# A change to a kernel

A Trainium2 kernel in Tile for eight cores. Each change is traced through the code before it is run; then its result is given, and at the end why.

## The inputs

From the reference program:

~~~python
D_MODEL = 1024
BATCH = 1
SEQ = 1024
DEPTH = 1
CHUNK = 64
N_MEM = 256
MEM_HEADS = 4
MEM_HEAD_DIM = D_MODEL // MEM_HEADS
MIX_WIDTH = D_MODEL
HG_WIDTH = MIX_WIDTH // 2
HG_HEADS = 4
HG_HEAD_DIM = HG_WIDTH // HG_HEADS
SB_WIDTH = MIX_WIDTH - HG_WIDTH
SB_HEADS = 8
SB_HEAD_DIM = SB_WIDTH // SB_HEADS
SB_BLOCK = 128
D_FF = 2816
IN_COLS = 4 * HG_WIDTH + 3 * SB_WIDTH
EPS = 1e-6
kernel_name = "hybrid_hgrn2_stickbreaking_macaron_layer"
_drawn_inputs = setup_float32
def setup_float32(seed: int = 0) -> dict:
    key = jax.random.key(0)
    ks = jax.random.split(key, 24)
    f32 = jnp.float32
    def w(k, shape, fan_in, gain=1.0):
        return (jax.random.normal(k, shape, f32) * (gain * fan_in ** -0.5)).astype(f32)
    def norm_gain(k, shape):
        return (1.0 + 0.02 * jax.random.normal(k, shape, f32)).astype(f32)
    return {
        "x": jax.random.normal(ks[0], (BATCH, SEQ, D_MODEL), f32),
        "mem": jax.random.normal(ks[1], (BATCH, N_MEM, D_MODEL), f32),
        "ffn1_norm": norm_gain(ks[2], (DEPTH, D_MODEL)),
        "ffn1_w_gu": w(ks[3], (DEPTH, D_MODEL, 2 * D_FF), D_MODEL),
        "ffn1_w_down": w(ks[4], (DEPTH, D_FF, D_MODEL), D_FF),
        "mix_norm": norm_gain(ks[5], (DEPTH, D_MODEL)),
        "w_in": w(ks[6], (DEPTH, D_MODEL, IN_COLS), D_MODEL),
        "hg_lb_raw": (0.5 * jax.random.normal(ks[7], (DEPTH + 1, HG_WIDTH), f32)).astype(f32),
        "hg_gnorm": norm_gain(ks[8], (DEPTH, HG_WIDTH)),
        "sb_gnorm": norm_gain(ks[9], (DEPTH, SB_WIDTH)),
        "w_out": w(ks[10], (DEPTH, MIX_WIDTH, D_MODEL), MIX_WIDTH),
        "mem_q_norm": norm_gain(ks[11], (DEPTH, D_MODEL)),
        "mem_kv_norm": norm_gain(ks[12], (DEPTH, D_MODEL)),
        "mem_w_q": w(ks[13], (DEPTH, D_MODEL, D_MODEL), D_MODEL),
        "mem_w_kv": w(ks[14], (DEPTH, D_MODEL, 2 * D_MODEL), D_MODEL),
        "mem_w_o": w(ks[15], (DEPTH, D_MODEL, D_MODEL), D_MODEL),
        "ffn2_norm": norm_gain(ks[16], (DEPTH, D_MODEL)),
        "ffn2_w_gu": w(ks[17], (DEPTH, D_MODEL, 2 * D_FF), D_MODEL),
        "ffn2_w_down": w(ks[18], (DEPTH, D_FF, D_MODEL), D_FF),
        "final_norm": norm_gain(ks[19], (D_MODEL,)),
    }
def setup_float32(seed=0):
    import zlib
    import numpy as np
    out = dict(_drawn_inputs(seed))
    spreads = {}
    factors = {'ffn1_norm': 5.357,
     'mix_norm': 2.816,
     'hg_gnorm': 8.0,
     'sb_gnorm': 14.311,
     'mem_q_norm': 8.0,
     'mem_kv_norm': 8.0,
     'ffn2_norm': 8.0,
     'final_norm': 8.052}
    for name, (base, spread) in spreads.items():
        noise = np.random.default_rng([zlib.crc32(name.encode()), seed]).standard_normal(out[name].shape)
        drawn = base * np.exp(spread * noise) if base else spread * noise
        out[name] = __import__('jax').numpy.asarray(drawn.astype(out[name].dtype))
    for name, factor in factors.items():
        out[name] = (out[name] * factor).astype(out[name].dtype)
    return out
def setup_inputs():
    return {k: jnp.asarray(v).astype(jnp.bfloat16) for k, v in setup_float32(0).items()}
~~~

## The kernel

This version passes the check below. Parts that the changes do not touch are left out, as marked.

~~~python
from concourse import mybir
import concourse.bass as bass
from concourse.masks import make_identity
BF = mybir.dt.bfloat16
F32 = mybir.dt.float32
H = mybir.dt.float16
A = mybir.ActivationFunctionType
ALU = mybir.AluOpType
AX = mybir.AxisListType
ET = mybir.EngineType
ALL = [list(range(8))]
EPS = 1e-6
RC = 63488
R2 = RC + 15872
R3 = R2 + 49152
E0 = 33792
IN_FLIGHT = 4
def input_shard_spec():
    return {"hg_lb_raw": (None, ("core_a", "core_b"))}
def kernel(tc, ins, outs):
    nc = tc.nc
    with (
        tc.sbuf_pool(name="P", bufs=1) as P,
        tc.sbuf_pool(name="R", bufs=1) as R,
        tc.psum_pool(name="PSA", bufs=2) as PSA,
        tc.psum_pool(name="PSM", bufs=4) as PSM,
        tc.psum_pool(name="PST", bufs=2) as PST,
        tc.manual_schedule(engines={ET.Pool, ET.SP, ET.Activation, ET.DVE, ET.PE}),
    ):
        body(tc, nc, ins, outs[0], P, R, PSA, PSM, PST)
def body(tc, nc, ins, out, P, R, PSA, PSM, PST):
    V, S, G, T = nc.vector, nc.scalar, nc.gpsimd, nc.tensor
    pid = nc.sync.partition_id()
    flight = []
    def rt(shape, dt, off, name):
        return R.tile(shape, dt, name=name, offset=off)
    def mm():
        return PSM.tile([128, 512], F32, name="mm")
    def acc():
        return PSA.tile([128, 512], F32, name="acc")
    def trp(dt=H):
        return PST.tile([128, 8, 128], dt, name="tr")
    def load(o, i):
        ins_ = nc.sync.dma_start(out=o, in_=i)
        if len(flight) >= IN_FLIGHT:
            tc.add_manual_dep(ins_.ins, flight[-IN_FLIGHT].ins.name,
                              mybir.DependencyInfo(mybir.DependencyClass.Sync, mybir.DependencyReason.DATA),
                              reason="bounded queue")
        flight.append(ins_)
        return ins_
    def copy(eng, o, i):
        if eng is S:
            S.activation(o, i, A.Copy)
        else:
            eng.tensor_copy(o, i)
    def bc(ap, n):
        return ap.unsqueeze(2).to_broadcast([ap.shape[0], ap.shape[1], n])
    def mid_bc(ap, n, m):
        return ap.unsqueeze(1).to_broadcast([ap.shape[0], n, m])
    def bcast(cc, dst, src, sem, kind="rearrange", pattern="R p S f -> S p R f"):
        cc.remote_dma_broadcast_einops(dst[:], src[:], remote_sem=sem, **{kind: pattern})
    r1 = rt([128, 8, 256], H, RC, "r1")
    r2 = rt([128, 8, 96], H, RC + 4096, "r2")
    qT = rt([64, 8, 128], H, RC + 5632, "qT")
    kT = rt([64, 8, 128], H, RC + 7680, "kT")
    vr = rt([128, 8, 64], H, RC + 9728, "vr")
    fr = rt([128, 8, 128], H, RC + 10752, "fr")
    qr = rt([128, 8, 128], H, RC + 12800, "qr")
    ir = rt([128, 8, 64], H, RC + 14848, "ir")
    kva = P.tile([128, 8, 512], H, name="kva")
    osr = P.tile([128, 8, 64], H, name="osr")
    ohr = P.tile([128, 8, 64], H, name="ohr")
    x3 = ins["x"][0].rearrange("(t p) c -> t p c", p=128)
    xs = [rt([128, 1024], BF, 2048 * t, f"x{t}") for t in range(8)]
    wg1 = rt([128, 8, 704], BF, 32768, "wg1")
    wg1h = wg1[:].bitcast(H)
    wgv = ins["ffn1_w_gu"][0].rearrange("(k p) (two c) -> p k two c", p=128, two=2)
    vrow = P.tile([46, 128], BF, name="vrow")
    load(xs[0][:], x3[0])
    S.dma_start(out=vrow[0:8, :], in_=ins["ffn1_norm"][0].rearrange("(k p) -> k p", p=128))
    S.preload_act_table_set("silu_and_others")
    for i, n in enumerate(("mix_norm", "mem_q_norm", "mem_kv_norm", "ffn2_norm")):
        S.dma_start(out=vrow[8 * i + 8:8 * i + 16, :], in_=ins[n][0].rearrange("(k p) -> k p", p=128))
    S.dma_start(out=vrow[40:44, :], in_=ins["sb_gnorm"][0].rearrange("(k p) -> k p", p=128))
    S.dma_start(out=vrow[44:46, :], in_=ins["hg_lb_raw"][:, :])
    for kh in range(2):
        ks = slice(4 * kh, 4 * kh + 4)
        for two in range(2):
            load(wg1[:, ks, 256 * two:256 * two + 256], wgv[:, ks, two, bass.ds(pid * 256, 256)])
    for t in range(1, 8):
        load(xs[t][:], x3[t])
    for two in range(2):
        load(wg1[:, :, 512 + 96 * two:608 + 96 * two], wgv[:, :, two, bass.ds(pid * 96 + 2048, 96)])
    zer = P.tile([128, 128], BF, name="zer")
    V.memset(zer[:], 0.0)
    warm = P.tile([128, 512], BF, name="hT")
    V.memset(warm[:], 0.0)
    def keep_warm(n):
        ps = acc()
        for _ in range(n):
            T.matmul(ps[:], zer[:], warm[:], start=True, stop=True)
    keep_warm(10)
    ident = P.tile([128, 128], BF, name="ident")
    make_identity(nc, ident[:])
    ident_h = P.tile([128, 128], H, name="ident_h")
    V.tensor_copy(ident_h[:], ident[:])
    onesf = P.tile([128, 128], F32, name="onesf")
    V.memset(onesf[:], 1.0)
    epst = P.tile([128, 1], F32, name="epst")
    V.memset(epst[:], EPS)
    mhalf = P.tile([128, 8], F32, name="mhalf")
    V.memset(mhalf[:], -0.5)
    def pow_rstd(dst):
        V.tensor_scalar(dst, dst, 1.0 / 1024, EPS, op0=ALU.mult, op1=ALU.add)
        G.tensor_tensor(dst, dst, mhalf[:, 0:dst.shape[1]], op=ALU.pow)
    vps = trp(BF)
    T.transpose(vps[:, 0, 0:8], vrow[0:8, :], ident[0:8, 0:8])
    vt0 = P.tile([128, 8], F32, name="vt0")
    V.tensor_copy(vt0[:], vps[:, 0, 0:8])
    cc1 = tc.collective(replica_groups=ALL,
                        shared_outs=[t[:] for t in (r1, r2, kva, fr, qT, kT, vr, qr, ir, ohr, osr)], sems=9)
    with cc1 as cc:
        s_r1, s_r2, s_kv, s_f, s_sb, s_q, s_iv, s_oh, s_os = cc.sems
        ss1 = P.tile([128, 8], F32, name="ss1")
        sqj = P.tile([128, 1024], BF, name="sqj")
        a1 = rt([128, 8, 256], H, 44032, "a1")
        a2 = rt([128, 8, 96], H, 48128, "a2")
        sil = P.tile([128, 512], H, name="sil")
        xT = []
        def prep(t):
            S.activation(sqj[:], xs[t][:], A.Square, accum_out=ss1[:, t:t + 1])
            pow_rstd(ss1[:, t:t + 1])
            xt = rt([128, 8, 128], BF, 16384 + 2048 * t, f"xT{t}")
            ps = trp(BF)
            for k in range(8):
                T.transpose(ps[:, k, :], xs[t][:, k * 128:(k + 1) * 128], ident[:])
            copy(V, xt[:], ps[:])
            xT.append(xt)
        def gate_up(t, a, c0, w):
            ps = mm()
            for k in range(8):
                T.matmul(ps[:, 0:2 * w], xT[t][:, k, :], wg1h[:, k, c0:c0 + 2 * w], start=(k == 0), stop=(k == 7))
            so = (t % 2) * 256
            S.activation(sil[:, so:so + w], ps[:, 0:w], A.Silu, scale=ss1[:, t:t + 1])
            V.scalar_tensor_tensor(a[:, t, :], ps[:, w:2 * w], ss1[:, t:t + 1], sil[:, so:so + w],
                                   op0=ALU.mult, op1=ALU.mult)
# ... lines 147 to 153 left out
        mem = rt([128, 2, 1024], BF, 49664, "mem")
        memh = mem[:].bitcast(H)
        mT = rt([128, 8, 256], H, 53760, "mT")
        wd1 = []
        wdv = ins["ffn1_w_down"][0].rearrange("(n two p) c -> n p two c", p=128, two=2)
        for n in range(11):
# ... lines 160 to 170 left out
            if n == 8:
                xown = P.tile([128, 1024], BF, name="xr0")
                load(xown[:], ins["x"][0][bass.ds(pid * 128, 128), :])
        winv = ins["w_in"][0].rearrange("(k p) c -> p k c", p=128)
        wg_in = {}
        for i, (n, c0) in enumerate((("f", 512), ("sq", 2048), ("sk", 2560), ("q", 0), ("i", 1024), ("sv", 3072), ("g", 1536))):
            w = rt([128, 8, 512], BF, R3 + 8192 * i, f"win_{n}")
            for half in range(4):
                ks = slice(2 * half, 2 * half + 2)
                load(w[:, ks, :], winv[:, ks, c0:c0 + 512])
            wg_in[n] = w
        ssm = P.tile([128, 2], F32, name="ssm")
        for t in range(8):
            if t + 2 < 8:
                prep(t + 2)
            gate_up(t, a1, 0, 256)
            if t == 4:
                trii = P.tile([128, 128], H, name="trii")
                G.memset(trii[:], 1.0)
                G.affine_select(out=trii[:], in_=trii[:], compare_op=ALU.is_ge, fill=0.0, base=0,
                                pattern=[[-1, 128]], channel_multiplier=1)
                mstr = P.tile([128, 128], H, name="mstr")
                G.memset(mstr[:], 1.0)
                G.affine_select(out=mstr[:], in_=mstr[:], compare_op=ALU.is_gt, fill=0.0, base=0,
                                pattern=[[1, 128]], channel_multiplier=-1)
                mincl = P.tile([128, 128], H, name="mincl")
                G.memset(mincl[:], 1.0)
                G.affine_select(out=mincl[:], in_=mincl[:], compare_op=ALU.is_ge, fill=0.0, base=0,
                                pattern=[[1, 128]], channel_multiplier=-1)
                mneg = P.tile([128, 128], BF, name="mneg")
                G.memset(mneg[:], 0.0)
                G.affine_select(out=mneg[:], in_=mneg[:], compare_op=ALU.is_gt, fill=-1e6, base=0,
                                pattern=[[1, 128]], channel_multiplier=-1)
                mpos = P.tile([128, 128], BF, name="mpos")
                G.memset(mpos[:], 0.0)
                G.affine_select(out=mpos[:], in_=mpos[:], compare_op=ALU.is_gt, fill=1e6, base=0,
                                pattern=[[1, 128]], channel_multiplier=-1)
                vps = trp(BF)
                T.transpose(vps[:, 0, 0:46], vrow[:, :], ident[0:46, 0:46])
                vt = P.tile([128, 46], F32, name="vt")
                V.tensor_copy(vt[:], vps[:, 0, 0:46])
            if t == 5:
                for k in range(8):
                    V.tensor_scalar(wg1h[:, k, 512:704], wg1[:, k, 512:704], vt0[:, k:k + 1], None, op0=ALU.mult)
            if t == 6:
                for m in range(2):
                    S.activation(sqj[:], mem[:, m, :], A.Square, accum_out=ssm[:, m:m + 1])
                pow_rstd(ssm[:])
        bcast(cc, r1, a1, s_r1)
        def mem_T(t):
            V.tensor_scalar(memh[:, t, :], mem[:, t, :], ssm[:, t:t + 1], None, op0=ALU.mult)
            ps = trp()
            for k in range(8):
                T.transpose(ps[:, k, :], memh[:, t, k * 128:(k + 1) * 128], ident_h[:])
            V.tensor_tensor(mT[:, :, t * 128:(t + 1) * 128], ps[:], bc(vt[:, 24:32], 128), op=ALU.mult)
        for t in range(3):
            gate_up(t, a2, 512, 96)
            if t < 2:
                mem_T(t)
        kvs = P.tile([128, 512], H, name="kvs")
        ps = mm()
        for k in range(8):
            T.matmul(ps[:, 0:256], wkv[:, k, 0, :], mT[:, k, :], start=(k == 0), stop=(k == 7))
        S.activation(kvs[:, 0:256], ps[:, 0:256], A.Copy)
        for n in range(2):
            ps = mm()
            for k in range(8):
                T.matmul(ps[:, 0:128], mT[:, k, n * 128:(n + 1) * 128], wkv[:, k, 1, :], start=(k == 0), stop=(k == 7))
            S.activation(kvs[:, 256 + n * 128:384 + n * 128], ps[:, 0:128], A.Copy)
        for t in range(3, 8):
            gate_up(t, a2, 512, 96)
        S.preload_act_table_set("natural_log_exp_and_others")
        bcast(cc, r2, a2, s_r2)
        bcast(cc, kva, kvs, s_kv, "repeat", "R p f -> S p R f")
        aT = rt([128, 22, 128], H, 57856, "aT")
        r1f = r1[:].rearrange("p r f -> p (r f)")
        r2f = r2[:].rearrange("p r f -> p (r f)")
        def transposes(dst, src, c0, n, eng):
            ps = trp()
            for c in range(n):
                T.transpose(ps[:, c, :], src[:, c * 128:(c + 1) * 128], ident_h[:])
            copy(eng, dst[:, c0:c0 + n, :], ps[:, 0:n, :])
        y0, y1 = acc(), acc()
        def down(y, h, lo, hi):
            for c in range(lo, hi):
                T.matmul(y[:], aT[:, c, :], wd1[c // 2][:, c % 2, h * 512:(h + 1) * 512],
                         start=(c == 0), stop=(c == 21))
        cc.wait_inc(s_r1, 16, acquire=[r1[:]])
        transposes(aT, r1f[:, 0:1024], 0, 8, V)
        transposes(aT, r1f[:, 1024:2048], 8, 8, S)
        for h, y in ((0, y0), (1, y1)):
            down(y, h, 0, 16)
        cc.wait_inc(s_r2, 16, acquire=[r2[:]])
        transposes(aT, r2f[:, :], 16, 6, V)
        for h, y in ((0, y0), (1, y1)):
            down(y, h, 16, 22)
        ssr = P.tile([128, 16], F32, name="ssr")
        def residual(h, y, scale, xin, xout, col):
            sl = slice(h * 512, (h + 1) * 512)
            V.scalar_tensor_tensor(xout[:, sl], y[:], scale, xin[:, sl], op0=ALU.mult, op1=ALU.add)
            S.activation(sqj[:, sl], xout[:, sl], A.Square, accum_out=ssr[:, col + h:col + h + 1])
        def rstd_of(dst, col, pool):
            V.tensor_tensor(dst, ssr[:, col:col + 1], ssr[:, col + 1:col + 2], op=ALU.add)
            if pool:
                pow_rstd(dst)
            else:
                S.activation(dst, dst, A.Ln, scale=1.0 / 1024, bias=epst[:])
                S.activation(dst, dst, A.Exp, scale=-0.5)
        def residual_T(y0, y1, scale, xin, xout, col, g0):
            hT = P.tile([128, 8, 128], H, name="hT")
            for h, y in ((0, y0), (1, y1)):
                residual(h, y, scale, xin, xout, col)
                ps = trp()
                for c in range(4):
                    T.transpose(ps[:, c, :], xout[:, (4 * h + c) * 128:(4 * h + c + 1) * 128], ident_h[:])
                V.tensor_tensor(hT[:, 4 * h:4 * h + 4, :], ps[:, 0:4, :],
                                bc(vt[:, g0 + 4 * h:g0 + 4 * h + 4], 128), op=ALU.mult)
            return hT
        def col_proj(w, c0, hT, after=None):
            ps = mm()
            psv = ps[:].rearrange("p (h t) -> p h t", h=4)
            for c in range(4):
                for k in range(4):
                    T.matmul(psv[:, c, :], w[:, k, c0 + c * 128:c0 + (c + 1) * 128], hT[:, k, :],
                             start=(c == 0 and k == 0), stop=False, skip_group_check=True)
            for c in range(4):
                for k in range(4, 8):
                    T.matmul(psv[:, c, :], w[:, k, c0 + c * 128:c0 + (c + 1) * 128], hT[:, k, :],
                             start=False, stop=(k == 7), skip_group_check=True)
            return psv
        x1 = P.tile([128, 1024], H, name="xr1")
        h2T = residual_T(y0, y1, 0.5, xown, x1, 0, 8)
        rs2 = P.tile([128, 1], F32, name="rs2")
        rstd_of(rs2[:], 0, True)
        dg = P.tile([128, 128], F32, name="dg")
        V.tensor_scalar(dg[:], ident[:], rs2[:], None, op0=ALU.mult)
        rbf = P.tile([128, 128], F32, name="rbf")
# ... lines 308 to 312 left out
        is_ = rt([128, 8, 64], H, 44032, "is")
        def proj_hg(psv, dst):
            for d in range(2):
                V.tensor_tensor(dst[:].rearrange("p (h d) t -> p h d t", d=2)[:, :, d, :], psv,
                                mid_bc(rbf[:], 4, 128), op=ALU.mult)
        def proj_sb(psv, dst):
            d4 = dst[:].rearrange("d (c h) t -> d c h t", h=2)
            for hh in range(2):
                p0 = slice(64 * hh, 64 * hh + 64)
                V.tensor_tensor(d4[:, :, hh, :], psv[p0], mid_bc(rbf[p0], 4, 128), op=ALU.mult)
        def proj_N(n, dst):
            ps = mm()
            for k in range(8):
                T.matmul(ps[:], h2T[:, k, :], wg_in[n][:, k, :], start=(k == 0), stop=(k == 7))
            S.activation(dst, ps[:], A.Copy, scale=rs2[:])
        pf = col_proj(wg_in["f"], 0, h2T)
        rbp = mm()
        T.matmul(rbp[:, 0:128], onesf[:], dg[:], start=True, stop=True)
        S.activation(rbf[:], rbp[:, 0:128], A.Copy)
        proj_hg(pf, fs)
        bcast(cc, fr, fs, s_f)
        proj_sb(col_proj(wg_in["sq"], 0, h2T), sqs)
        bcast(cc, qT, sqs, s_sb)
        proj_sb(col_proj(wg_in["sk"], 0, h2T), sks)
        bcast(cc, kT, sks, s_sb)
        cc.wait_inc(s_f, 16, acquire=[fr[:]])
        lbw = P.tile([128, 8], F32, name="lbw")
        V.tensor_tensor(lbw[:, 0:1], vt[:, 44:45], vt[:, 45:46], op=ALU.subtract)
        V.tensor_scalar(lbw[:, 1:2], lbw[:, 0:1], 40.0, -40.0, op0=ALU.min, op1=ALU.max)
        e = rt([128, 1024], F32, 18432, "e")
        L1 = rt([128, 1024], F32, 22528, "L1")
        L2 = rt([128, 1024], F32, 26624, "L2")
        B = rt([128, 1024], F32, 30720, "B")
        S.activation(lbw[:, 2:3], lbw[:, 1:2], A.Exp)
        S.activation(lbw[:, 3:4], lbw[:, 2:3], A.Ln, bias=1.0)
        V.tensor_tensor(lbw[:, 4:5], lbw[:, 1:2], lbw[:, 3:4], op=ALU.subtract)
        S.activation(lbw[:, 5:6], lbw[:, 4:5], A.Exp)
        frf = fr[:].rearrange("p r t -> p (r t)")
        qrf = qr[:].rearrange("p r t -> p (r t)")
        V.tensor_scalar(frf, frf, -1.0, 44.0, op0=ALU.mult, op1=ALU.min)
        S.activation(e[:], frf, A.Exp)
        S.activation(L1[:], e[:], A.Ln, bias=1.0)
        S.activation(L2[:], e[:], A.Ln, scale=lbw[:, 5:6], bias=1.0)
        Lk = rt([128, 1024], F32, 53248, "Lk")
        V.scalar_tensor_tensor(Lk[:], frf, lbw[:, 3:4], L1[:], op0=ALU.subtract, op1=ALU.subtract)
        proj_hg(col_proj(wg_in["q"], 0, h2T), qs)
        bcast(cc, qr, qs, s_q)
        proj_N("i", is_[:].rearrange("p s f -> p (s f)"))
        bcast(cc, ir, is_, s_iv)
        proj_N("sv", vs[:].rearrange("p s f -> p (s f)"))
        bcast(cc, vr, vs, s_iv)
        gx = rt([128, 512], H, 57856, "gx")
        proj_N("g", gx[:])
        ghg = rt([128, 512], BF, 58880, "ghg")
        load(ghg[:], ins["hg_gnorm"][0].partition_broadcast(128))
        wout = rt([128, 8, 1024], BF, R2, "wout")
        wmq = rt([128, 8, 1024], BF, R2 + 16384, "wmq")
        wmo = rt([128, 8, 1024], BF, R2 + 32768, "wmo")
        for w, n in ((wout, "w_out"), (wmq, "mem_w_q"), (wmo, "mem_w_o")):
            wvw = ins[n][0].rearrange("(k p) c -> p k c", p=128)
            for q in range(8):
                load(w[:, q, :], wvw[:, q, :])
        wg2 = []
        wg2v = ins["ffn2_w_gu"][0].rearrange("(k p) (two b c) -> p k two b c", p=128, two=2, b=8)
        def load_wg2(b):
            w = rt([128, 2, 8, 352], BF, R3 + 11264 * b if b < 5 else 11264 * (b - 5), f"wg2_{b}")
            for two in range(2):
                for kh in range(2):
                    load(w[:, two, 4 * kh:4 * kh + 4, :], wg2v[:, 4 * kh:4 * kh + 4, two, b, :])
            wg2.append(w)
# ... lines 383 to 388 left out
        D = rt([128, 1024], F32, 26624, "D")
# ... lines 390 to 396 left out
        ww = P.tile([128, 8, 4, 4], F32, name="ww")
        wwh = P.tile([128, 8, 4, 4], BF, name="wwh")
        fsc = P.tile([128, 7, 4], F32, name="fsc")
        fsh = P.tile([128, 7, 4], BF, name="fsh")
        dcy = P.tile([128, 8], F32, name="dcy")
        V.tensor_tensor(ww[:], mids.unsqueeze(3).to_broadcast([128, 8, 4, 4]),
                        mids.unsqueeze(2).to_broadcast([128, 8, 4, 4]), op=ALU.subtract)
        V.tensor_scalar(ww[:], ww[:], 0.0, None, op0=ALU.min)
        V.tensor_tensor(fsc[:], B4[:, 1:8, :, 15], B4[:, 0:7, 3, 15:16].to_broadcast([128, 7, 4]), op=ALU.subtract)
        V.memset(dcy[:, 0:1], 0.0)
        cc.wait_inc(s_sb, 32, acquire=[qT[:], kT[:]])
        off = [0]
        for j in range(8):
            off.append(off[-1] + (8 - j) * 128)
        off.append(off[-1])
        sp = rt([128, 4608], H, 0, "sp")
        sw = rt([128, 4608], H, 9216, "sw")
        qTn = rt([64, 1024], H, 32768, "qTn")
        qTf = qT[:].rearrange("p r t -> p (r t)")
        S.preload_act_table_set("softplus")
        pieces = []
        for j in reversed(range(8)):
            c = 0
            n = (8 - j) * 128
            while c < n:
                w = min(512, n - c)
                pieces.append((j, c, w))
                c += w
        for j, c, w in pieces:
            ps = mm()
            o = off[j] + c
            T.matmul(ps[:, 0:w], kT[:, j, :], qTf[:, j * 128 + c:j * 128 + c + w], start=True, stop=(c > 0),
                     skip_group_check=True)
            if c == 0:
                T.matmul(ps[:, 0:128], ident[:], mneg[:], start=False, stop=True, skip_group_check=True)
            S.activation(sp[:, o:o + w], ps[:, 0:w], A.Softplus, scale=0.125)
            lo = max(c, 128)
            if lo < c + w:
                V.tensor_tensor(sp[:, off[j] + lo:o + w], sp[:, off[j] + lo:o + w],
                                sp[:, off[j + 1] + lo - 128:off[j + 1] + c + w - 128], op=ALU.add)
        V.tensor_scalar(qTn[:], qTf, -0.125, None, op0=ALU.mult)
        S.preload_act_table_set("natural_log_exp_and_others")
        S.activation(wwh[:], ww[:], A.Exp)
        S.activation(Kb[:].rearrange("p c i t -> p (c i t)"), Lk[:], A.Exp)
        S.activation(Eq[:], D[:], A.Exp)
        S.activation(fsh[:], fsc[:], A.Exp)
        S.activation(dcy[:, 1:8], fsc[:, :, 3], A.Exp)
        Qm4 = Qm[:].rearrange("p (c i t) -> p c i t", c=8, i=4)
        Ki = [Kb, None, None, None]
        for i, ko, eng in ((3, 53248, V), (1, 55296, G), (2, 56320, G)):
            ki = rt([128, 8, i + 1, 32], BF, ko, f"ki{i}")
# ... lines 448 to 452 left out
        KdN = rt([128, 8, 128], BF, 18432, "KdN")
# ... lines 454 to 456 left out
        ohs = rt([128, 8, 64], H, 31744, "ohs")
        op_ = acc()
        opv = op_[:].rearrange("p (c v) -> p c v", c=8)
        def hg_state():
            ps = trp(BF)
            for c in range(8):
                T.transpose(ps[:, c, :], Ki[3][:, c, :, :].rearrange("p i t -> p (i t)"), ident[:])
            cc.wait_inc(s_q, 16, acquire=[qr[:]])
            V.tensor_tensor(Qm[:], qrf, Eq[:], op=ALU.mult)
            V.tensor_copy(KdN[:], ps[:])
            V.tensor_tensor(Qi[:, 1:8, :, :].rearrange("p c i t -> p (c i) t"),
                            Qm4[:, 1:8, :, :].rearrange("p c i t -> p (c i) t"),
                            bc(fsh[:].rearrange("p c i -> p (c i)"), 32), op=ALU.mult)
        def hg_kv():
            cc.wait_inc(s_iv, 32, acquire=[ir[:], vr[:]])
            kvp = mm()
            kvp3 = kvp[:].rearrange("p (v c) -> p v c", c=8)
            for c in range(8):
                T.matmul(kvp3[:, :, c], KdN[:, c, :], ir[:, c, :], start=True, stop=True, skip_group_check=True)
            V.tensor_tensor_scan(Sal[:].rearrange("p v c -> p (v c)"), dcb[:].rearrange("p v c -> p (v c)"),
                                 kvp[:], 0.0, op0=ALU.mult, op1=ALU.add)
        def hg_att(g):
            ps = mm()
            psv = ps[:].rearrange("p (c t) -> p c t", c=4)
            T.matmul(ps[:], zer[:], Qm[:, 0:512], start=True, stop=False, skip_group_check=True)
            for cc_ in range(4):
                c = 4 * g + cc_
                for i in range(4):
                    n = 32 * (i + 1)
                    T.matmul(psv[0:n, cc_, 32 * i:32 * i + 32],
                             Ki[i][:, c, 0:i + 1, :].rearrange("p i t -> p (i t)"), Qm4[:, c, i, :],
                             start=False, stop=(cc_ == 3 and i == 3), skip_group_check=True)
            V.tensor_tensor(At[:, 4 * g:4 * g + 4, :], psv, mid_bc(mincl[:], 4, 128), op=ALU.mult)
        def hg_out():
            for c in range(8):
                T.matmul(opv[:, c, :], At[:, c, :], ir[:, c, :], start=True, stop=(c == 0))
                if c:
                    T.matmul(opv[:, c, :], Qi[:, c, :, :].rearrange("p i t -> p (i t)"), Sal[:, :, c - 1],
                             start=False, stop=True)
            V.tensor_copy(ohs[:].rearrange("p c v -> p (c v)"), op_[:])
            bcast(cc, ohr, ohs, s_oh)
        ops = acc()
        def sb_weights(j, c, w):
            ps = mm()
            o = off[j] + c
            T.matmul(ps[:, 0:w], kT[:, j, :], qTn[:, j * 128 + c:j * 128 + c + w], start=True, stop=False,
                     skip_group_check=True)
            if c == 0:
                T.matmul(ps[:, 0:128], ident[:], mpos[:], start=False, stop=False, skip_group_check=True)
            lo = max(c, 128)
            if lo < c + w:
                T.matmul(ps[:, lo - c:w], mstr[:], sp[:, off[j + 1] + lo - 128:off[j + 1] + c + w - 128],
                         start=False, stop=False, skip_group_check=True)
            T.matmul(ps[:, 0:w], trii[:], sp[:, o:o + w], start=False, stop=True, skip_group_check=True)
            S.activation(sw[:, o:o + w], ps[:, 0:w], A.Exp, scale=-1.0)
        def sb_values(j):
            for i in range(j, 8):
                o = off[j] + (i - j) * 128
                T.matmul(ops[:, i * 64:(i + 1) * 64], sw[:, o:o + 128], vr[:, j, :], start=(j == 7), stop=(j == 0),
                         skip_group_check=True)
        hg_steps = {3: hg_state, 5: hg_kv, 6: lambda: hg_att(0), 7: lambda: hg_att(1), 9: hg_out}
        for n, (j, c, w) in enumerate(pieces):
            sb_weights(j, c, w)
            if n in hg_steps:
                hg_steps[n]()
        for j in reversed(range(8)):
            sb_values(j)
        V.tensor_copy(oss[:].rearrange("p c v -> p (c v)"), ops[:])
        bcast(cc, osr, oss, s_os)
        ge = rt([128, 512], F32, 59904, "ge")
        gs = rt([128, 512], H, 61952, "gs")
        V.tensor_scalar(ge[:], gx[:], -1.0, 44.0, op0=ALU.mult, op1=ALU.min)
        S.activation(ge[:], ge[:], A.Exp)
        S.activation(ge[:], ge[:], A.Ln, bias=1.0)
        S.activation(gs[:], ge[:], A.Exp, scale=-1.0)
        V.tensor_tensor(gx[:], gx[:], ghg[:], op=ALU.mult)
        V.tensor_tensor(gx[:], gx[:], gs[:], op=ALU.mult)
        cc.wait_inc(s_kv, 16, acquire=[kva[:]])
        cc.wait_inc(s_oh, 16, acquire=[ohr[:]])
        cc.wait_inc(s_os, 16, acquire=[osr[:]])
    for b in range(5, 8):
        load_wg2(b)
# ... lines 539 to 541 left out
    on = rt([128, 1024], H, E0 + 2048, "on")
    oT = rt([128, 8, 128], H, E0 + 4096, "oT")
    hst = P.tile([128, 12], F32, name="hst")
    def head_norm(src, nh, hd, c0, dst):
        f = src[:].rearrange("p r v -> p (r v)")
        V.tensor_tensor(sqh[:], f, f, op=ALU.mult)
        st = hst[:, c0:c0 + nh]
        V.tensor_reduce(st, sqh[:].rearrange("p (h d) -> p h d", h=nh), AX.X, ALU.add)
        S.activation(st, st, A.Ln, scale=1.0 / hd, bias=epst[:])
        S.activation(st, st, A.Exp, scale=-0.5)
        V.tensor_tensor(dst.rearrange("p (h d) -> p h d", h=nh), f.rearrange("p (h d) -> p h d", h=nh),
                        bc(st, hd), op=ALU.mult)
    y0, y1 = acc(), acc()
    def w_out(lo, hi):
        for h, y in ((0, y0), (1, y1)):
            for c in range(lo, hi):
                T.matmul(y[:], oT[:, c, :], wout[:, c, h * 512:(h + 1) * 512], start=(c == 0), stop=(c == 7))
    head_norm(ohr, 4, 128, 8, on[:, 0:512])
    V.tensor_tensor(on[:, 0:512], on[:, 0:512], gx[:], op=ALU.mult)
    ps = trp()
    for c in range(4):
        T.transpose(ps[:, c, :], on[:, c * 128:(c + 1) * 128], ident_h[:])
    V.tensor_copy(oT[:, 0:4, :], ps[:, 0:4, :])
    w_out(0, 4)
    head_norm(osr, 8, 64, 0, on[:, 512:1024])
    ps = trp()
    for c in range(4):
        T.transpose(ps[:, c, :], on[:, 512 + c * 128:640 + c * 128], ident_h[:])
    V.tensor_tensor(oT[:, 4:8, :], ps[:, 0:4, :], bc(vt[:, 40:44], 128), op=ALU.mult)
    w_out(4, 8)
    x2 = P.tile([128, 1024], H, name="xr0")
    h3T = residual_T(y0, y1, 1.0, x1, x2, 2, 16)
    rs3 = P.tile([128, 1], F32, name="rs3")
    rstd_of(rs3[:], 2, False)
    V.tensor_scalar(rs3[:], rs3[:], 0.0625, None, op0=ALU.mult)
    q2T = rt([128, 8, 128], H, E0 + 6144, "q2T")
    pr = rt([128, 4, 256], H, E0 + 8192, "pr")
    mst = P.tile([128, 12], F32, name="mst")
    pT = rt([128, 8, 128], H, E0 + 10240, "pT")
    o2T = rt([128, 8, 128], H, E0 + 12288, "o2T")
    dgh = P.tile([128, 4, 128], H, name="sil")
    def scores(g):
        ps = mm()
        psv = ps[:].rearrange("p (h n) -> p h n", h=2)
        for hh in range(2):
            for dc in range(2):
                r_ = (2 * g + hh) * 2 + dc
                T.matmul(psv[:, hh, :], q2T[:, r_, :], kva[:, r_, 0:256], start=(dc == 0), stop=(dc == 1))
        mx = mst[:, 2 * g:2 * g + 2]
        V.tensor_reduce(mx, psv, AX.X, ALU.max)
        V.tensor_scalar(mx, mx, rs3[:], -1.0, op0=ALU.mult, op1=ALU.mult)
        for hh in range(2):
            h = 2 * g + hh
            S.activation(pr[:, h, :], psv[:, hh, :], A.Exp, scale=rs3[:], bias=mst[:, h:h + 1],
                         accum_out=mst[:, 4 + h:5 + h])
    def probs_T(g):
        V.reciprocal(mst[:, 8 + 2 * g:10 + 2 * g], mst[:, 4 + 2 * g:6 + 2 * g])
        for hh in range(2):
            h = 2 * g + hh
            V.tensor_scalar(dgh[:, h, :], ident_h[:], mst[:, 8 + h:9 + h], None, op0=ALU.mult)
        ps = mm()
        psv = ps[:].rearrange("p (r t) -> p r t", r=4)
        for hh in range(2):
            h = 2 * g + hh
            for n in range(2):
                T.matmul(psv[:, 2 * hh + n, :], pr[:, h, n * 128:(n + 1) * 128], dgh[:, h, :], start=True, stop=True)
        copy(S if g else V, pT[:, 4 * g:4 * g + 4, :], psv)
    def values(g):
        ps = mm()
        psv = ps[:].rearrange("p (r t) -> p r t", r=4)
        for r4 in range(4):
            r_ = 4 * g + r4
            for n in range(2):
                T.matmul(psv[:, r4, :], kva[:, r_, 256 + n * 128:384 + n * 128], pT[:, (r_ // 2) * 2 + n, :],
                         start=(n == 0), stop=(n == 1))
        copy(S if g else V, o2T[:, 4 * g:4 * g + 4, :], psv)
    copy(V, q2T[:, 0:4, :], col_proj(wmq, 0, h3T))
    psv = col_proj(wmq, 512, h3T)
    scores(0)
    copy(S, q2T[:, 4:8, :], psv)
    scores(1)
    probs_T(0)
    values(0)
    probs_T(1)
    values(1)
    y0, y1 = acc(), acc()
    for lo, hi in ((0, 4), (4, 8)):
        for h, y in ((0, y0), (1, y1)):
            for c in range(lo, hi):
                T.matmul(y[:], o2T[:, c, :], wmo[:, c, h * 512:(h + 1) * 512], start=(c == 0), stop=(c == 7))
    for n in range(11):
        w = rt([128, 2, 1024], BF, R2 + 4096 * n, f"wd2_{n}")
        for two in range(2):
            load(w[:, two, :], wdv2[n][:, two, :])
        wd2.append(w)
    x3_ = P.tile([128, 1024], H, name="xr1")
    h4T = residual_T(y0, y1, 1.0, x2, x3_, 4, 32)
    S.preload_act_table_set("silu_and_others")
    rs4 = P.tile([128, 1], F32, name="rs4")
    rstd_of(rs4[:], 4, True)
    gfin = rt([128, 1024], BF, E0 + 27648, "gfin")
    S.dma_start(out=gfin[:], in_=ins["final_norm"][:].partition_broadcast(128))
    af = rt([128, 2816], H, E0 + 14336, "af")
    sil = P.tile([128, 512], H, name="sil")
# ... lines 646 to 661 left out
    y0, y1 = acc(), acc()
    def down2(y, h, lo, hi):
        for c in range(lo, hi):
            T.matmul(y[:], aT2[:, c, :], wd2[c // 2][:, c % 2, h * 512:(h + 1) * 512],
                     start=(c == 0), stop=(c == 21))
# ... lines 667 to 672 left out
    rs5 = P.tile([128, 1], F32, name="rs5")
    with tc.collective(replica_groups=ALL, shared_outs=[ya0[:], ya1[:]], sems=2) as cc:
# ... lines 675 to 687 left out
        bcast(cc, ya1, u1, s_y1, "repeat", "R p f -> S p R f")
        cc.wait_inc(s_y0, 16, acquire=[ya0[:]])
        cc.wait_inc(s_y1, 16, acquire=[ya1[:]])
    ov = out[0].rearrange("(r p) c -> p r c", p=128)
    for q in range(2):
        nc.sync.dma_start(out=ov[:, 4 * q:4 * q + 4, 512:1024], in_=ya1[:, 4 * q:4 * q + 4, 0:512])
    rsr = P.tile([128, 8], F32, name="rsr")
# ... lines 695 to 700 left out
~~~

## The check

Each version is built for the chip and then run in the instruction-level simulator with its race detector on. The run must end, and the outputs must be finite and agree with the reference within bounds. A version can fail by a data race, a semaphore race, a deadlock, NaN or inf, wrong values, a read of memory that it has not written, or a refusal by the build. The simulator fills memory that was never written with NaN and refuses most reads of bytes that still belong to an earlier tile. Tile gives a tile its slot at its first write; tiles of one tag take their slots in the order in which the code first writes them, while other ready work may be reordered; a deadlock over slots is found when the kernel is built. The race detector takes semaphore waits and drains, with what follows from them, as order. Queue order serves between TensorE's matmuls and transposes, except in the row-tile case below; on another engine it does not order a compute instruction's write after an earlier compute instruction's read, whatever the distance. It also counts as data races, when nothing orders them, two engines on one PSUM bank and 32-partition quadrant, reads included; two matmuls from different row tiles of one tiling mode into one bank and quadrant; and two Pool instructions in which different Q7 cores both read or both write the same 16 partitions, the cores being counted from each operand's start partition. A wait on an engine's compute instruction covers its earlier compute instructions. Most reads of SBUF or PSUM bytes last written under another tensor's name are refused, padding included.

## Change 1, to the kernel above

~~~diff
--- before.py
+++ after.py
@@ -58,11 +58,11 @@
     def mid_bc(ap, n, m):
         return ap.unsqueeze(1).to_broadcast([ap.shape[0], n, m])
     def bcast(cc, dst, src, sem, kind="rearrange", pattern="R p S f -> S p R f"):
-        cc.remote_dma_broadcast_einops(dst[:], src[:], remote_sem=sem, **{kind: pattern})
+        cc.remote_dma_broadcast_einops(dst[0:src.shape[0]], src[:], remote_sem=sem, **{kind: pattern})
     r1 = rt([128, 8, 256], H, RC, "r1")
     r2 = rt([128, 8, 96], H, RC + 4096, "r2")
-    qT = rt([64, 8, 128], H, RC + 5632, "qT")
-    kT = rt([64, 8, 128], H, RC + 7680, "kT")
+    qT = rt([128, 8, 128], H, RC + 5632, "qT")
+    kT = rt([128, 8, 128], H, RC + 7680, "kT")
     vr = rt([128, 8, 64], H, RC + 9728, "vr")
     fr = rt([128, 8, 128], H, RC + 10752, "fr")
     qr = rt([128, 8, 128], H, RC + 12800, "qr")
@@ -70,6 +70,8 @@
     kva = P.tile([128, 8, 512], H, name="kva")
     osr = P.tile([128, 8, 64], H, name="osr")
     ohr = P.tile([128, 8, 64], H, name="ohr")
+    for t_ in (qT, kT):
+        G.memset(t_[64:128, :, :], 0.0)
     x3 = ins["x"][0].rearrange("(t p) c -> t p c", p=128)
     xs = [rt([128, 1024], BF, 2048 * t, f"x{t}") for t in range(8)]
     wg1 = rt([128, 8, 704], BF, 32768, "wg1")
@@ -77,6 +79,7 @@
     wgv = ins["ffn1_w_gu"][0].rearrange("(k p) (two c) -> p k two c", p=128, two=2)
     vrow = P.tile([46, 128], BF, name="vrow")
     load(xs[0][:], x3[0])
+    load(xs[1][:], x3[1])
     S.dma_start(out=vrow[0:8, :], in_=ins["ffn1_norm"][0].rearrange("(k p) -> k p", p=128))
     S.preload_act_table_set("silu_and_others")
     for i, n in enumerate(("mix_norm", "mem_q_norm", "mem_kv_norm", "ffn2_norm")):
@@ -87,7 +90,7 @@
         ks = slice(4 * kh, 4 * kh + 4)
         for two in range(2):
             load(wg1[:, ks, 256 * two:256 * two + 256], wgv[:, ks, two, bass.ds(pid * 256, 256)])
-    for t in range(1, 8):
+    for t in range(2, 8):
         load(xs[t][:], x3[t])
     for two in range(2):
         load(wg1[:, :, 512 + 96 * two:608 + 96 * two], wgv[:, :, two, bass.ds(pid * 96 + 2048, 96)])
@@ -95,11 +98,11 @@
     V.memset(zer[:], 0.0)
     warm = P.tile([128, 512], BF, name="hT")
     V.memset(warm[:], 0.0)
-    def keep_warm(n):
-        ps = acc()
+    def keep_warm(n, rhs):
+        ps = mm()
         for _ in range(n):
-            T.matmul(ps[:], zer[:], warm[:], start=True, stop=True)
-    keep_warm(10)
+            T.matmul(ps[:], zer[:], rhs, start=True, stop=True)
+    keep_warm(10, warm[:])
     ident = P.tile([128, 128], BF, name="ident")
     make_identity(nc, ident[:])
     ident_h = P.tile([128, 128], H, name="ident_h")
@@ -118,7 +121,7 @@
     vt0 = P.tile([128, 8], F32, name="vt0")
     V.tensor_copy(vt0[:], vps[:, 0, 0:8])
     cc1 = tc.collective(replica_groups=ALL,
-                        shared_outs=[t[:] for t in (r1, r2, kva, fr, qT, kT, vr, qr, ir, ohr, osr)], sems=9)
+                        shared_outs=[t[:] for t in (r1, r2, kva, fr, vr, qr, ir, ohr, osr)] + [qT[0:64], kT[0:64]], sems=9)
     with cc1 as cc:
         s_r1, s_r2, s_kv, s_f, s_sb, s_q, s_iv, s_oh, s_os = cc.sems
         ss1 = P.tile([128, 8], F32, name="ss1")
@@ -180,11 +183,17 @@
                 load(w[:, ks, :], winv[:, ks, c0:c0 + 512])
             wg_in[n] = w
         ssm = P.tile([128, 2], F32, name="ssm")
+        def mem_T(t):
+            V.tensor_scalar(memh[:, t, :], mem[:, t, :], ssm[:, t:t + 1], None, op0=ALU.mult)
+            ps = trp()
+            for k in range(8):
+                T.transpose(ps[:, k, :], memh[:, t, k * 128:(k + 1) * 128], ident_h[:])
+            V.tensor_tensor(mT[:, :, t * 128:(t + 1) * 128], ps[:], bc(vt[:, 24:32], 128), op=ALU.mult)
         for t in range(8):
+            gate_up(t, a1, 0, 256)
             if t + 2 < 8:
                 prep(t + 2)
-            gate_up(t, a1, 0, 256)
-            if t == 4:
+            if t == 2:
                 trii = P.tile([128, 128], H, name="trii")
                 G.memset(trii[:], 1.0)
                 G.affine_select(out=trii[:], in_=trii[:], compare_op=ALU.is_ge, fill=0.0, base=0,
@@ -209,24 +218,18 @@
                 T.transpose(vps[:, 0, 0:46], vrow[:, :], ident[0:46, 0:46])
                 vt = P.tile([128, 46], F32, name="vt")
                 V.tensor_copy(vt[:], vps[:, 0, 0:46])
+            if t == 4:
+                for m in range(2):
+                    S.activation(sqj[:], mem[:, m, :], A.Square, accum_out=ssm[:, m:m + 1])
+                pow_rstd(ssm[:])
             if t == 5:
                 for k in range(8):
                     V.tensor_scalar(wg1h[:, k, 512:704], wg1[:, k, 512:704], vt0[:, k:k + 1], None, op0=ALU.mult)
-            if t == 6:
-                for m in range(2):
-                    S.activation(sqj[:], mem[:, m, :], A.Square, accum_out=ssm[:, m:m + 1])
-                pow_rstd(ssm[:])
+            if t >= 6:
+                mem_T(t - 6)
         bcast(cc, r1, a1, s_r1)
-        def mem_T(t):
-            V.tensor_scalar(memh[:, t, :], mem[:, t, :], ssm[:, t:t + 1], None, op0=ALU.mult)
-            ps = trp()
-            for k in range(8):
-                T.transpose(ps[:, k, :], memh[:, t, k * 128:(k + 1) * 128], ident_h[:])
-            V.tensor_tensor(mT[:, :, t * 128:(t + 1) * 128], ps[:], bc(vt[:, 24:32], 128), op=ALU.mult)
         for t in range(3):
             gate_up(t, a2, 512, 96)
-            if t < 2:
-                mem_T(t)
         kvs = P.tile([128, 512], H, name="kvs")
         ps = mm()
         for k in range(8):
@@ -240,6 +243,13 @@
         for t in range(3, 8):
             gate_up(t, a2, 512, 96)
         S.preload_act_table_set("natural_log_exp_and_others")
+        lbw = P.tile([128, 8], F32, name="lbw")
+        V.tensor_tensor(lbw[:, 0:1], vt[:, 44:45], vt[:, 45:46], op=ALU.subtract)
+        V.tensor_scalar(lbw[:, 1:2], lbw[:, 0:1], 40.0, -40.0, op0=ALU.min, op1=ALU.max)
+        S.activation(lbw[:, 2:3], lbw[:, 1:2], A.Exp)
+        S.activation(lbw[:, 3:4], lbw[:, 2:3], A.Ln, bias=1.0)
+        V.tensor_tensor(lbw[:, 4:5], lbw[:, 1:2], lbw[:, 3:4], op=ALU.subtract)
+        S.activation(lbw[:, 5:6], lbw[:, 4:5], A.Exp)
         bcast(cc, r2, a2, s_r2)
         bcast(cc, kva, kvs, s_kv, "repeat", "R p f -> S p R f")
         aT = rt([128, 22, 128], H, 57856, "aT")
@@ -336,17 +346,10 @@
         proj_sb(col_proj(wg_in["sk"], 0, h2T), sks)
         bcast(cc, kT, sks, s_sb)
         cc.wait_inc(s_f, 16, acquire=[fr[:]])
-        lbw = P.tile([128, 8], F32, name="lbw")
-        V.tensor_tensor(lbw[:, 0:1], vt[:, 44:45], vt[:, 45:46], op=ALU.subtract)
-        V.tensor_scalar(lbw[:, 1:2], lbw[:, 0:1], 40.0, -40.0, op0=ALU.min, op1=ALU.max)
         e = rt([128, 1024], F32, 18432, "e")
         L1 = rt([128, 1024], F32, 22528, "L1")
         L2 = rt([128, 1024], F32, 26624, "L2")
         B = rt([128, 1024], F32, 30720, "B")
-        S.activation(lbw[:, 2:3], lbw[:, 1:2], A.Exp)
-        S.activation(lbw[:, 3:4], lbw[:, 2:3], A.Ln, bias=1.0)
-        V.tensor_tensor(lbw[:, 4:5], lbw[:, 1:2], lbw[:, 3:4], op=ALU.subtract)
-        S.activation(lbw[:, 5:6], lbw[:, 4:5], A.Exp)
         frf = fr[:].rearrange("p r t -> p (r t)")
         qrf = qr[:].rearrange("p r t -> p (r t)")
         V.tensor_scalar(frf, frf, -1.0, 44.0, op0=ALU.mult, op1=ALU.min)
@@ -361,8 +364,6 @@
         bcast(cc, ir, is_, s_iv)
         proj_N("sv", vs[:].rearrange("p s f -> p (s f)"))
         bcast(cc, vr, vs, s_iv)
-        gx = rt([128, 512], H, 57856, "gx")
-        proj_N("g", gx[:])
         ghg = rt([128, 512], BF, 58880, "ghg")
         load(ghg[:], ins["hg_gnorm"][0].partition_broadcast(128))
         wout = rt([128, 8, 1024], BF, R2, "wout")
@@ -404,14 +405,14 @@
         V.tensor_scalar(ww[:], ww[:], 0.0, None, op0=ALU.min)
         V.tensor_tensor(fsc[:], B4[:, 1:8, :, 15], B4[:, 0:7, 3, 15:16].to_broadcast([128, 7, 4]), op=ALU.subtract)
         V.memset(dcy[:, 0:1], 0.0)
-        cc.wait_inc(s_sb, 32, acquire=[qT[:], kT[:]])
+        cc.wait_inc(s_sb, 32, acquire=[qT[0:64], kT[0:64]])
         off = [0]
         for j in range(8):
             off.append(off[-1] + (8 - j) * 128)
         off.append(off[-1])
         sp = rt([128, 4608], H, 0, "sp")
         sw = rt([128, 4608], H, 9216, "sw")
-        qTn = rt([64, 1024], H, 32768, "qTn")
+        qTn = rt([128, 1024], H, 32768, "qTn")
         qTf = qT[:].rearrange("p r t -> p (r t)")
         S.preload_act_table_set("softplus")
         pieces = []
@@ -434,6 +435,8 @@
             if lo < c + w:
                 V.tensor_tensor(sp[:, off[j] + lo:o + w], sp[:, off[j] + lo:o + w],
                                 sp[:, off[j + 1] + lo - 128:off[j + 1] + c + w - 128], op=ALU.add)
+        gx = rt([128, 512], H, 57856, "gx")
+        proj_N("g", gx[:])
         V.tensor_scalar(qTn[:], qTf, -0.125, None, op0=ALU.mult)
         S.preload_act_table_set("natural_log_exp_and_others")
         S.activation(wwh[:], ww[:], A.Exp)
@@ -462,8 +465,8 @@
             for c in range(8):
                 T.transpose(ps[:, c, :], Ki[3][:, c, :, :].rearrange("p i t -> p (i t)"), ident[:])
             cc.wait_inc(s_q, 16, acquire=[qr[:]])
+            V.tensor_copy(KdN[:], ps[:])
             V.tensor_tensor(Qm[:], qrf, Eq[:], op=ALU.mult)
-            V.tensor_copy(KdN[:], ps[:])
             V.tensor_tensor(Qi[:, 1:8, :, :].rearrange("p c i t -> p (c i) t"),
                             Qm4[:, 1:8, :, :].rearrange("p c i t -> p (c i) t"),
                             bc(fsh[:].rearrange("p c i -> p (c i)"), 32), op=ALU.mult)
@@ -514,23 +517,29 @@
                 o = off[j] + (i - j) * 128
                 T.matmul(ops[:, i * 64:(i + 1) * 64], sw[:, o:o + 128], vr[:, j, :], start=(j == 7), stop=(j == 0),
                          skip_group_check=True)
+        ge = rt([128, 512], F32, 59904, "ge")
+        gs = rt([128, 512], H, 61952, "gs")
+        V.tensor_scalar(ge[:], gx[:], -1.0, 44.0, op0=ALU.mult, op1=ALU.min)
+        def gate(n):
+            if n == 0:
+                S.activation(ge[:], ge[:], A.Exp)
+            elif n == 1:
+                S.activation(ge[:], ge[:], A.Ln, bias=1.0)
+            else:
+                S.activation(gs[:], ge[:], A.Exp, scale=-1.0)
+                V.tensor_tensor(gx[:], gx[:], ghg[:], op=ALU.mult)
+                V.tensor_tensor(gx[:], gx[:], gs[:], op=ALU.mult)
         hg_steps = {3: hg_state, 5: hg_kv, 6: lambda: hg_att(0), 7: lambda: hg_att(1), 9: hg_out}
         for n, (j, c, w) in enumerate(pieces):
             sb_weights(j, c, w)
             if n in hg_steps:
                 hg_steps[n]()
+            if 6 <= n < 9:
+                gate(n - 6)
         for j in reversed(range(8)):
             sb_values(j)
         V.tensor_copy(oss[:].rearrange("p c v -> p (c v)"), ops[:])
         bcast(cc, osr, oss, s_os)
-        ge = rt([128, 512], F32, 59904, "ge")
-        gs = rt([128, 512], H, 61952, "gs")
-        V.tensor_scalar(ge[:], gx[:], -1.0, 44.0, op0=ALU.mult, op1=ALU.min)
-        S.activation(ge[:], ge[:], A.Exp)
-        S.activation(ge[:], ge[:], A.Ln, bias=1.0)
-        S.activation(gs[:], ge[:], A.Exp, scale=-1.0)
-        V.tensor_tensor(gx[:], gx[:], ghg[:], op=ALU.mult)
-        V.tensor_tensor(gx[:], gx[:], gs[:], op=ALU.mult)
         cc.wait_inc(s_kv, 16, acquire=[kva[:]])
         cc.wait_inc(s_oh, 16, acquire=[ohr[:]])
         cc.wait_inc(s_os, 16, acquire=[osr[:]])
@@ -563,6 +572,7 @@
         T.transpose(ps[:, c, :], on[:, c * 128:(c + 1) * 128], ident_h[:])
     V.tensor_copy(oT[:, 0:4, :], ps[:, 0:4, :])
     w_out(0, 4)
+    keep_warm(8, wout[:, 0, 0:512])
     head_norm(osr, 8, 64, 0, on[:, 512:1024])
     ps = trp()
     for c in range(4):
@@ -580,55 +590,50 @@
     pT = rt([128, 8, 128], H, E0 + 10240, "pT")
     o2T = rt([128, 8, 128], H, E0 + 12288, "o2T")
     dgh = P.tile([128, 4, 128], H, name="sil")
-    def scores(g):
-        ps = mm()
-        psv = ps[:].rearrange("p (h n) -> p h n", h=2)
-        for hh in range(2):
-            for dc in range(2):
-                r_ = (2 * g + hh) * 2 + dc
-                T.matmul(psv[:, hh, :], q2T[:, r_, :], kva[:, r_, 0:256], start=(dc == 0), stop=(dc == 1))
-        mx = mst[:, 2 * g:2 * g + 2]
+    sc_ps = []
+    def scores(h):
+        if h % 2 == 0:
+            sc_ps.append(mm())
+        psv = sc_ps[-1][:].rearrange("p (h n) -> p h n", h=2)[:, h % 2, :]
+        for dc in range(2):
+            T.matmul(psv, q2T[:, 2 * h + dc, :], kva[:, 2 * h + dc, 0:256], start=(dc == 0), stop=(dc == 1))
+        mx = mst[:, h:h + 1]
         V.tensor_reduce(mx, psv, AX.X, ALU.max)
         V.tensor_scalar(mx, mx, rs3[:], -1.0, op0=ALU.mult, op1=ALU.mult)
-        for hh in range(2):
-            h = 2 * g + hh
-            S.activation(pr[:, h, :], psv[:, hh, :], A.Exp, scale=rs3[:], bias=mst[:, h:h + 1],
-                         accum_out=mst[:, 4 + h:5 + h])
-    def probs_T(g):
-        V.reciprocal(mst[:, 8 + 2 * g:10 + 2 * g], mst[:, 4 + 2 * g:6 + 2 * g])
-        for hh in range(2):
-            h = 2 * g + hh
-            V.tensor_scalar(dgh[:, h, :], ident_h[:], mst[:, 8 + h:9 + h], None, op0=ALU.mult)
+        S.activation(pr[:, h, :], psv, A.Exp, scale=rs3[:], bias=mx, accum_out=mst[:, 4 + h:5 + h])
+    def probs_T(h):
+        V.reciprocal(mst[:, 8 + h:9 + h], mst[:, 4 + h:5 + h])
+        V.tensor_scalar(dgh[:, h, :], ident_h[:], mst[:, 8 + h:9 + h], None, op0=ALU.mult)
+        ps = PST.tile([128, 2, 128], F32, name="tr")
+        for n in range(2):
+            T.matmul(ps[:, n, :], pr[:, h, n * 128:(n + 1) * 128], dgh[:, h, :], start=True, stop=True)
+        copy(S if h % 2 else V, pT[:, 2 * h:2 * h + 2, :], ps[:])
+    def values(h):
         ps = mm()
-        psv = ps[:].rearrange("p (r t) -> p r t", r=4)
-        for hh in range(2):
-            h = 2 * g + hh
+        psv = ps[:, 0:256].rearrange("p (r t) -> p r t", r=2)
+        for dc in range(2):
             for n in range(2):
-                T.matmul(psv[:, 2 * hh + n, :], pr[:, h, n * 128:(n + 1) * 128], dgh[:, h, :], start=True, stop=True)
-        copy(S if g else V, pT[:, 4 * g:4 * g + 4, :], psv)
-    def values(g):
-        ps = mm()
-        psv = ps[:].rearrange("p (r t) -> p r t", r=4)
-        for r4 in range(4):
-            r_ = 4 * g + r4
-            for n in range(2):
-                T.matmul(psv[:, r4, :], kva[:, r_, 256 + n * 128:384 + n * 128], pT[:, (r_ // 2) * 2 + n, :],
+                T.matmul(psv[:, dc, :], kva[:, 2 * h + dc, 256 + n * 128:384 + n * 128], pT[:, 2 * h + n, :],
                          start=(n == 0), stop=(n == 1))
-        copy(S if g else V, o2T[:, 4 * g:4 * g + 4, :], psv)
+        copy(V if h % 2 else S, o2T[:, 2 * h:2 * h + 2, :], psv)
+    def mem_out(h):
+        for half, y in ((0, y0), (1, y1)):
+            for c in (2 * h, 2 * h + 1):
+                T.matmul(y[:], o2T[:, c, :], wmo[:, c, half * 512:(half + 1) * 512], start=(c == 0), stop=(c == 7))
+    y0, y1 = acc(), acc()
     copy(V, q2T[:, 0:4, :], col_proj(wmq, 0, h3T))
     psv = col_proj(wmq, 512, h3T)
     scores(0)
-    copy(S, q2T[:, 4:8, :], psv)
     scores(1)
-    probs_T(0)
-    values(0)
-    probs_T(1)
-    values(1)
-    y0, y1 = acc(), acc()
-    for lo, hi in ((0, 4), (4, 8)):
-        for h, y in ((0, y0), (1, y1)):
-            for c in range(lo, hi):
-                T.matmul(y[:], o2T[:, c, :], wmo[:, c, h * 512:(h + 1) * 512], start=(c == 0), stop=(c == 7))
+    copy(V, q2T[:, 4:8, :], psv)
+    for h in range(4):
+        probs_T(h)
+        if h < 2:
+            scores(h + 2)
+        if h:
+            mem_out(h - 1)
+        values(h)
+    mem_out(3)
     for n in range(11):
         w = rt([128, 2, 1024], BF, R2 + 4096 * n, f"wd2_{n}")
         for two in range(2):
~~~

### Trace

1. The hunks, in order.
 - `bcast` writes to `dst[0:src.shape[0]]`. `qT` and `kT` grow from 64 to 128 partitions, with a new `G.memset(t_[64:128, :, :], 0.0)` for each.
 - The load of `xs[1]` moves up.
 - `keep_warm` takes an `mm` bank and a moving operand.
 - `shared_outs` and the `s_sb` acquire name `[0:64]`.
 - `mem_T`, `prep`, the masks, `ssm` and `lbw` move.
 - `gx` moves after the softplus pieces, and `qTn` grows to 128 partitions.
 - The `KdN` and `Qm` writes swap. The gate work moves into the piece loop.
 - A second `keep_warm(8, ...)` is added.
 - Memory attention goes per head, with `probs_T` in tag `tr` and `mem_out` in the `acc` pair.

2. Padding values. Who writes partitions 64 to 127 of `kT` and `qT` before `kT[:, j, :]` is read over 128? The two memsets do, under those same names, and the broadcasts fill 0 to 63. `qTn` is -0.125 times `qTf` over 128 partitions, so its upper half is zero. The contraction gains 64 zero terms, and the values hold. The byte columns do not grow, because a 64-partition tile already reserved them on all 128.

3. The memsets as Pool instructions. Which cores do the work? The check counts cores from each operand's start partition. The start is 64 and the length 64, so core 0 writes partitions 64 to 79, core 1 writes 80 to 95, core 2 writes 96 to 111 and core 3 writes 112 to 127. Both memsets use the same assignment, so they agree with each other.
 The next Pool work printed is `make_identity(nc, ident[:])`, which fills a [128, 128] tile. For an operand starting at 0, core 4 writes partitions 64 to 79 and core 7 writes 112 to 127. Different cores therefore write the same 16-partition groups in neighbouring Pool instructions.

4. Does anything order those two? The tiles differ (`qT`/`kT` against `ident`), so no data dependence asks for a wait. The lines between are SP and Activation DMAs, `S.preload_act_table_set("silu_and_others")`, two `V.memset` calls and TensorE matmuls into `mm`. None of them reads `qT` or `kT`, and none makes Pool wait for its own memset. The Trainium skill's GPSIMD page states that consecutive Pool instructions are not a barrier between Q7 cores and that a core starts N+1 once its own share of N is done. Queue order therefore does not close it. The internals of `make_identity` are not printed; if its diagonal fill is a Pool instruction, as for the masks built with `G.affine_select`, the pair is unordered.

5. Could a later event close it for other Pool work? `V.tensor_copy(ident_h[:], ident[:])` waits for `ident`, and such a wait covers the earlier Pool instructions. A `G.tensor_tensor` in `pow_rstd`, fed by later V work, inherits that order. The exposed pair is thus the memsets against the first identity instructions. The other printed Pool calls start at partition 0, so the mismatch in cores is new.

6. Front of the kernel. `gate_up(0)` now precedes `prep(2)`; does `xT[0]` exist? Lines 147 to 153 are left out, but the old loop also reached `gate_up(0)` having prepared only `t + 2` in the loop, so 0 and 1 come from before it. `vt` is written at t=2, `ssm` at t=4, and `mem_T(0)` and `mem_T(1)` run at t=6 and t=7, so the writers come first. `lbw` reads `vt` after t=2 and stays in the Ln/Exp set. These close.

7. `gx` moved. `win_g` sits at R3+49152 to R3+57344, and `wg2_4` at R3+45056 to R3+56320, so they overlap. The first five `load_wg2` calls are in left-out lines. If they come before the new `proj_N("g")`, an SP load waits for a TensorE read later in the code. TensorE needs `h2T`, `win_g` and an `mm` bank there, none of them from a load queued behind it, so no cycle is shown. `gx` at 57856 to 58880 clears `ghg` at 58880.

8. Gate steps. The pieces number 1+1+1+1+2+2+2+2 = 12. Steps at n = 6, 7, 8 run Exp, Ln, Exp. At n=8 VectorE waits for `gs`, which ScalarE writes after piece 8's Exp, and TensorE feeds that without needing `hg_out` at n=9. No cycle. `ge` at 59904 to 61952 and `gs` at 61952 to 62976 end below RC = 63488. The offsets of `At`, `Sal` and `Eq` are left out, so an overlap there, or one between `KdN` and `Eq` under the swap, cannot be judged.

9. Attention per head. `scores(0)` and `scores(1)` share an `mm` bank: does VectorE read the first half while TensorE writes the second? Both are one tile, and Tile serializes two engines on one bank of a tensor, so TensorE waits for the reduce and the Exp. `start` on head 1 clears bits only after head 0's two matmuls have finished, and the data stays.
 Slots: columns 0 and 1 take two, the two score tiles take two. `values(0)` can take the first column slot, freed by its VectorE copy, and `values(1)` the second. `values(2)` can take the first score tile's slot, freed after Exp(1), and `values(3)` the slot of `values(0)`, freed by its ScalarE copy, which comes before Exp(3). No wait turns back.

10. `probs_T` uses [128, 2, 128] F32, 1024 bytes, in the 2 KiB `tr` slot; its single-matmul groups do not need old bits. `mem_out` starts at c=0 and stops at c=7 in each `acc` bank. `keep_warm` writes finite products that nothing reads, and `wout[:, 0]` is loaded and already used by `w_out(0, 4)`.

11. The values, slots and later moves hold on the printed lines. The exposed fault comes at the top: memsets whose cores 0 to 3 write partitions 64 to 127, followed on Pool by full-height identity writes in which cores 4 to 7 cover them, with no wait between. The forecast is a data race, tempered by the unprinted body of `make_identity`.

Verdict before the run: it fails with a data race (chance of passing: 30 in 100).

### Result

The version passed the check.

## Why change 1 passed

A near version deadlocked:

~~~text
concourse.bass_interp.DeadlockException: Deadlock detected!
Tile hT_750 (needed by I-758, InstTensorTensor from kernel.py::296) is waiting for a slot of tag 'hT' (without tag= or offset=, a tile's tag is its name) of pool 'P' (bufs=1); all of that tag's slots are held by hT_160.
Tile wg2_0_989 (needed by I-990, InstDMACopy from kernel.py::44) is waiting for a slot of tag 'offset=128512 bytes=11264 bufs=1 align_bytes=32' of pool 'R' (bufs=1); live tiles on the bytes of that tag's free slots: win_f_276, win_sq_281.
If the tiles on a line above must be live at the same time, raise bufs= for their tag or give some of them another tag.
[cut]
~~~

From that version to this one:

~~~diff
--- before.py
+++ after.py
@@ -99,9 +99,9 @@
     warm = P.tile([128, 512], BF, name="hT")
     V.memset(warm[:], 0.0)
-    def keep_warm(n):
+    def keep_warm(n, rhs):
         ps = mm()
         for _ in range(n):
-            T.matmul(ps[:], zer[:], warm[:], start=True, stop=True)
-    keep_warm(10)
+            T.matmul(ps[:], zer[:], rhs, start=True, stop=True)
+    keep_warm(10, warm[:])
     ident = P.tile([128, 128], BF, name="ident")
     make_identity(nc, ident[:])
@@ -573,5 +573,5 @@
     V.tensor_copy(oT[:, 0:4, :], ps[:, 0:4, :])
     w_out(0, 4)
-    keep_warm(8)
+    keep_warm(8, wout[:, 0, 0:512])
     head_norm(osr, 8, 64, 0, on[:, 512:1024])
     ps = trp()
~~~

The place where the near version broke is the second warm-up. `warm` is a `P` tile named "hT", and `residual_T` later makes another tile of that name with `hT = P.tile([128, 8, 128], H, name="hT")`. Pool `P` has `bufs=1`, so the first must be released before the second is first written.

In the near version `keep_warm(8)` still multiplied by `warm[:]`, after `w_out(0, 4)`. That read comes after the first `residual_T` has to write its own `hT`. The message says so: `hT_750`, needed by I-758, waits for the slot held by `hT_160`, which is `warm`, the only tile of that name made before the first `residual_T`. The `wg2_0_989` line is likely a consequence: `win_f_276` and `win_sq_281` stay live because their projections need `h2T`.

This version passes the operand in: `keep_warm(10, warm[:])` is the last use of `warm`, and `keep_warm(8, wout[:, 0, 0:512])` reads a tile that `w_out(0, 4)` has just read. The deciding rule, one slot per tag until its tile's last access, is supported by the message and by `bufs=1`.

The message names no PSUM tag; both versions of the near diff already use `ps = mm()`. The padding of `qT` and `kT` is written by the two memsets, and the run reports no race there.

On a chip. No chip run of this version is shown, and a pass in the simulator leaves that open.

The trace in hindsight. The conclusion of steps 4, 5 and 11, that the memsets and the identity writes are an exposed pair, went wrong: the run reports no race. The counting of cores in step 3 stands, but its last sentence took `make_identity(nc, ident[:])` to be full-height Pool writes straight after `G.memset(t_[64:128, :, :], 0.0)`, and that body is not printed. The printed lines do not show why no race was reported. That the tiles differ does not settle it, since the check's rule speaks of the same 16 partitions and names no bytes.

Step 10 visited the line that mattered, `keep_warm(8, wout[:, 0, 0:512])`, but checked only values and loading. It never asked how long `warm`, named "hT", stays live.

Step 2 says the broadcasts fill partitions 0 to 63 without showing it; the `proj_sb` slices `psv[p0]` of 64 partitions support it.

To carry over. When a helper that reads a tile is called again later, check whether another tile of the same name in a `bufs=1` pool is first written between the calls. A Pool core race forecast from a helper whose body is not printed rests on that body, so hold it as open.
